# A change to a kernel

A Trainium2 kernel in Tile for eight cores. Each change is traced through the code before it is run; then its result is given, and at the end why.

## The inputs

From the reference program:

~~~python
D_MODEL = 1024
BATCH = 1
SEQ = 512
DEPTH = 2
POOL_WINDOWS = (2, 4, 8, 16)
N_POOL_GROUPS = len(POOL_WINDOWS)
POOL_WIDTH = D_MODEL
POOL_GROUP = POOL_WIDTH // N_POOL_GROUPS
SSD_EXPAND = 2
SSD_INNER = SSD_EXPAND * D_MODEL
SSD_HEAD_DIM = 64
SSD_HEADS = SSD_INNER // SSD_HEAD_DIM
SSD_GROUPS = 4
SSD_HEADS_PER_GROUP = SSD_HEADS // SSD_GROUPS
SSD_STATE = 128
SSD_CONV = 5
SSD_CHUNK = 128
SSD_CONV_CH = SSD_INNER + 2 * SSD_GROUPS * SSD_STATE
N_BRANCHES = 2
D_FF = 2816
FFN_CONV = 3
ALPHA = (2 * DEPTH) ** 0.25
BETA = (8 * DEPTH) ** -0.25
LN_EPS = 1e-5
RMS_EPS = 1e-5
IN_SPLITS = (POOL_WIDTH, POOL_WIDTH + SSD_INNER, POOL_WIDTH + SSD_INNER + SSD_CONV_CH,
             POOL_WIDTH + SSD_INNER + SSD_CONV_CH + 2 * SSD_HEADS)
IN_COLS = IN_SPLITS[-1] + N_BRANCHES * D_MODEL
kernel_name = 'hybrid_pool_ssd_convffn_encoder'
_drawn_inputs = setup_float32
def setup_float32(seed: int = 0) -> dict:
    key = jax.random.key(0)
    ks = jax.random.split(key, 21)
    nrm = lambda k, shp, sc: jax.random.normal(k, shp, jnp.float32) * sc
    L = DEPTH
    dt0 = jnp.exp(jax.random.uniform(ks[8], (L, 2, SSD_HEADS), jnp.float32,
                                     np.log(1e-3), np.log(1e-1)))
    return {
        'x': nrm(ks[0], (BATCH, SEQ, D_MODEL), 1.0),
        'w_in': nrm(ks[1], (L, D_MODEL, IN_COLS), D_MODEL ** -0.5),
        'pool_w': nrm(ks[2], (L, N_POOL_GROUPS, POOL_GROUP, POOL_GROUP), POOL_GROUP ** -0.5),
        'pool_scale': 1.0 + nrm(ks[3], (L, POOL_WIDTH), 0.02),
        'ssd_conv_w': nrm(ks[4], (L, SSD_CONV, SSD_CONV_CH), SSD_CONV ** -0.5),
        'ssd_conv_b': nrm(ks[5], (L, SSD_CONV_CH), 0.02),
        'a_log': jnp.log(jax.random.uniform(ks[6], (L, 2, SSD_HEADS), jnp.float32, 1.0, 16.0)),
        'dt_bias': dt0 + jnp.log(-jnp.expm1(-dt0)),
        'd_skip': 1.0 + nrm(ks[7], (L, SSD_HEADS), 0.02),
        'ssd_norm_g': 1.0 + nrm(ks[9], (L, SSD_INNER), 0.02),
        'w_ssd_proj': nrm(ks[10], (L, SSD_INNER, D_MODEL), SSD_INNER ** -0.5),
        'w_out': nrm(ks[11], (L, D_MODEL, D_MODEL), BETA * D_MODEL ** -0.5),
        'ln1_g': 1.0 + nrm(ks[12], (L, D_MODEL), 0.02),
        'ln1_b': nrm(ks[13], (L, D_MODEL), 0.02),
        'w_up': nrm(ks[14], (L, D_MODEL, 2 * D_FF), D_MODEL ** -0.5),
        'ffn_conv_w': nrm(ks[15], (L, FFN_CONV, 2 * D_FF), FFN_CONV ** -0.5),
        'ffn_conv_b': nrm(ks[16], (L, 2 * D_FF), 0.02),
        'w_down': nrm(ks[17], (L, D_FF, D_MODEL), BETA * D_FF ** -0.5),
        'ln2_g': 1.0 + nrm(ks[18], (L, D_MODEL), 0.02),
        'ln2_b': nrm(ks[19], (L, D_MODEL), 0.02),
    }
def setup_float32(seed=0):
    import zlib
    import numpy as np
    out = dict(_drawn_inputs(seed))
    spreads = {}
    factors = {'pool_scale': 8.0,
     'ssd_conv_b': 6.519,
     'd_skip': 8.0,
     'ssd_norm_g': 8.0,
     'ffn_conv_b': 6.077}
    for name, (base, spread) in spreads.items():
        noise = np.random.default_rng([zlib.crc32(name.encode()), seed]).standard_normal(out[name].shape)
        drawn = base * np.exp(spread * noise) if base else spread * noise
        out[name] = __import__('jax').numpy.asarray(drawn.astype(out[name].dtype))
    for name, factor in factors.items():
        out[name] = (out[name] * factor).astype(out[name].dtype)
    return out
def setup_inputs():
    return {k: jnp.asarray(v).astype(jnp.bfloat16) for k, v in setup_float32(0).items()}
~~~

## The kernel

This version passes the check below. Parts that the changes do not touch are left out, as marked.

~~~python
import numpy as np
import ml_dtypes
import concourse.bass as bass
from contextlib import ExitStack
from concourse import mybir
BF = mybir.dt.bfloat16
F32 = mybir.dt.float32
AF = mybir.ActivationFunctionType
OP = mybir.AluOpType
GROUPS = [list(range(8))]
L = 2
D = 1024
# ... lines 13 to 44 left out
def _consts():
    k = np.arange(128)
    ident = np.eye(128)
# ... lines 48 to 55 left out
A_PS = 18
NA = 19
# ... lines 58 to 61 left out
NB = 72
def kernel(tc, ins, outs):
# ... lines 64 to 66 left out
    ctab = nc.inline_tensor(_consts(), name="const_tab")
    V, S, G, T, SP = nc.vector, nc.scalar, nc.gpsimd, nc.tensor, nc.sync
    with ExitStack() as es:
        cp = es.enter_context(tc.sbuf_pool(name="const", bufs=1))
        wp = es.enter_context(tc.sbuf_pool(name="wts", bufs=1))
        ap = es.enter_context(tc.sbuf_pool(name="acts", bufs=1))
        tp = es.enter_context(tc.sbuf_pool(name="tmp", bufs=2))
        pmm = es.enter_context(tc.psum_pool(name="pmm", bufs=2))
        pw = es.enter_context(tc.psum_pool(name="pw", bufs=2))
        py = es.enter_context(tc.psum_pool(name="py", bufs=1))
        psm = es.enter_context(tc.psum_pool(name="psm", bufs=1))
        pf = es.enter_context(tc.psum_pool(name="pf", bufs=1))
        def mmp(shape, dt=F32, name="mmp"):
            return pmm.tile(shape, dt, name=name, tag="mm")
        def wps(shape, dt=F32, name="wps"):
            return pw.tile(shape, dt, name=name, tag="w")
        def sps(shape, dt=F32, name="sps"):
            return psm.tile(shape, dt, name=name, tag="s")
        def fps_(shape, dt=F32, name="fil"):
            return pf.tile(shape, dt, name=name, tag="f")
        def yps(t, shape, name):
            return py.tile(shape, F32, name=name, tag=f"y{t}")
        x_tok = ap.tile([128, 4, D], BF, name="x_tok", tag="bl")
# ... lines 90 to 96 stand in the diff
        tri = (tf, tb)
        strict = (sf, sb)
# ... lines 99 to 104 stand in the diff
        dtb = cp.tile([128, L, 8], BF, name="dtb")
        alg = cp.tile([128, L, 8], BF, name="alg")
        dsr = cp.tile([128, L * 4], BF, name="dsr")
        dcol = cp.tile([128, L, 2], F32, name="dcol")
        cw, cb_ = ins["ssd_conv_w"], ins["ssd_conv_b"]
        c0 = pid * 256
        cB = 2048 + pid * 128
        def load_early_rows():
            G.dma_start(out=rowsA[A_CWB : A_CWB + 5, :, :], in_=cw[:, :, bass.ds(cB, 128)].rearrange("l k c -> k l c"))
            G.dma_start(out=rowsA[A_CBB : A_CBB + 1, :, :], in_=cb_[:, bass.ds(cB, 128)].unsqueeze(0))
            for t in range(2):
                G.dma_start(
                    out=rowsA[A_CW + 5 * t : A_CW + 5 * t + 5, :, :],
                    in_=cw[:, :, bass.ds(c0 + 128 * t, 128)].rearrange("l k c -> k l c"),
                )
# ... lines 120 to 133 stand in the diff
            for r, n in ((B_L1G, "ln1_g"), (B_L1B, "ln1_b"), (B_L2G, "ln2_g"), (B_L2B, "ln2_b")):
                SP.dma_start(out=rowsB[r : r + 8, :, :], in_=ins[n][:, :].rearrange("l (k c) -> k l c", c=128))
            for gv in range(2):
                fo_ = pid * 352 + 2816 * gv
                fw, fb = ins["ffn_conv_w"], ins["ffn_conv_b"]
                for j in range(2):
                    r = B_FW + 6 * gv + 3 * j
                    SP.dma_start(
                        out=rowsB[r : r + 3, :, :], in_=fw[:, :, bass.ds(fo_ + 128 * j, 128)].rearrange("l k c -> k l c")
                    )
                r = B_FW2 + 3 * gv
                SP.dma_start(out=rowsB[r : r + 3, :, 0:96], in_=fw[:, :, bass.ds(fo_ + 256, 96)].rearrange("l k c -> k l c"))
                r = B_FB + 2 * gv
                SP.dma_start(out=rowsB[r : r + 2, :, :], in_=fb[:, bass.ds(fo_, 256)].rearrange("l (k c) -> k l c", c=128))
                r = B_FB2 + gv
                SP.dma_start(out=rowsB[r : r + 1, :, 0:96], in_=fb[:, bass.ds(fo_ + 256, 96)].unsqueeze(0))
# ... lines 150 to 153 left out
        colsA = cp.tile([128, L, NA], F32, name="colsA")
        colsB = cp.tile([128, L, NB], F32, name="colsB")
        nega = cp.tile([128, L, 8], F32, name="nega")
        w_in = ins["w_in"]
        def alloc_in(l):
            return dict(
                dt=wp.tile([128, 8, 64], BF, name=f"wdt{l}", tag="wdt"),
                B=wp.tile([128, 8, 128], BF, name=f"wB{l}", tag="wB"),
                xs=wp.tile([128, 8, 256], BF, name=f"wxs{l}", tag="wxs"),
                z=wp.tile([128, 8, 256], BF, name=f"wz{l}", tag="wz"),
                p=wp.tile([128, 8, 128], BF, name=f"wpl{l}", tag="wpl"),
                g0=wp.tile([128, 8, 128], BF, name=f"wg0{l}", tag="wg0"),
                g1=wp.tile([128, 8, 128], BF, name=f"wg1{l}", tag="wg1"),
                pm=wp.tile([128, 2, 128], BF, name=f"wpm{l}", tag="wpm"),
            )
# ... lines 169 to 177 stand in the diff
                ld("g0", 6208 + pid * 128, 128),
                ld("p", pid * 128, 128),
                SP.dma_start(out=w["pm"][:], in_=ins["pool_w"][l, 0, :, :].rearrange("(k p) c -> p k c", p=128)),
            ]
        def load_ssd(l):
            ws = wp.tile([128, 16, D], BF, name=f"wssd{l}", tag="wssd")
            r = []
            for q in range(8):
                r.append(
                    SP.dma_start(
                        out=ws[:, 2 * q : 2 * q + 2, :],
                        in_=ins["w_ssd_proj"][l, 256 * q : 256 * q + 256, :].rearrange("(k p) c -> p k c", p=128),
# ... lines 190 to 192 left out
        def load_out(l):
            wo = wp.tile([128, 8, D], BF, name=f"wout{l}", tag="wout")
            r = []
            for q in range(4):
                r.append(
# ... lines 198 to 203 left out
        def load_ffn(l):
            wu = wp.tile([128, 2, 8, 352], BF, name=f"wup{l}", tag="wup")
            wd = wp.tile([128, 3, D], BF, name=f"wdn{l}", tag="wdn")
            r = []
            for gv in range(2):
                r.append(
                    SP.dma_start(
                        out=wu[:, gv, :, :],
                        in_=ins["w_up"][l, :, bass.ds(pid * 352 + 2816 * gv, 352)].rearrange("(k p) c -> p k c", p=128),
                    )
                )
            r.append(SP.dma_start(out=wd[:, 0:2, :], in_=ins["w_down"][l, 0:256, :].rearrange("(k p) c -> p k c", p=128)))
            r.append(SP.dma_start(out=wd[0:96, 2, :], in_=ins["w_down"][l, 256:352, :]))
            return wu, wd, r
        def gate(loads, inst):
            for ld in loads:
                tc.add_manual_dep(
                    ld.ins,
                    inst.ins.name,
                    mybir.DependencyInfo(mybir.DependencyClass.Sync, mybir.DependencyReason.DATA),
                    reason="meter",
                )
        win = alloc_in(0)
        load_early_rows()
        load_in(0, win)
        SP.dma_start(out=ptb[:], in_=ptab[bass.ds(pid, 1), :, :].rearrange("o p (n c) -> (o p) n c", n=4))
# ... lines 230 to 232 left out
        pend, pend2 = ls, lo_
        def new_xT(nm):
            return ap.tile([128, 8, 512], BF, name=nm, tag="xT")
        xT = new_xT("xTi")
        for i in range(4):
            for q in range(2):
                ps = mmp([128, 4, 128], BF, name="xtp")
                for d in range(4):
                    T.transpose(ps[:, d, :], x_tok[:, i, 512 * q + 128 * d : 512 * q + 128 * d + 128], ident)
# ... lines 242 to 248 stand in the diff
            o = 0
            for base, w in parts:
# ... lines 251 to 257 stand in the diff
            ps = wps([128, NA], BF, name="rowsT")
# ... lines 259 to 268 stand in the diff
            for n, r in enumerate((B_L1G, B_L1B, B_L2G, B_L2B)):
                order(G.tensor_copy(lnx[:, n, :, :], colsB[:, l, r : r + 8].unsqueeze(2).to_broadcast([128, 8, 64])), after)
            return lnx
        def expand_ng(l, after):
            ngx = ap.tile([128, 2, 8, 64], BF, name=f"ngx{l}", tag="ngx")
            for t in range(2):
                order(
                    G.tensor_copy(
                        ngx[:, t, :, :], colsB[:, l, B_NG + t : B_NG + 16 : 2].unsqueeze(2).to_broadcast([128, 8, 64])
                    ),
                    after,
                )
            return ngx
        def cA(l, r):
            return colsA[:, l, r : r + 1]
        def cB_(l, r, w=128):
            return colsB[0:w, l, r : r + 1]
        def rhs_x(d):
            return xT[:, d, :]
        def in_half(ps, w, k0, h):
            lo, hi = HALF[h]
            first = None
            for d in range(8):
                last = T.matmul(
                    ps[:, lo:hi], w[:, d, k0 : k0 + 128], xT[:, d, lo:hi], start=(h == 0 and d == 0), stop=(d == 7),
# ... lines 294 to 297 left out
        def in_tile(w, k0, nm, alloc=mmp):
            ps = alloc([128, 512], name=nm)
            first, _ = in_half(ps, w, k0, 0)
            in_half(ps, w, k0, 1)
            return ps, first
        def table(func, *after):
            inst = S.activation(junk[:], eps[:], func)
# ... lines 305 to 325 stand in the diff
            return (eng or V).scalar_tensor_tensor(dst, th[:], 1.0, xh, OP.add, OP.mult)
        def conv_pe(ps, n, pc, dst):
            cin = tp.tile([128, 512], BF, name="cin", tag="cin", bufs=3)
            ci = S.copy(cin[:], ps[:])
            T.matmul(
                pc[:], dgc[:, 6 * n + 5, :], ones1.unsqueeze(1).to_broadcast([128, 4, 128]), start=True, stop=False,
                skip_group_check=True,
            )
            for k in (2, 0, 1, 3, 4):
                sft = k - 2
                a, b = ((-sft, 512), (0, 512 + sft)) if sft < 0 else ((0, 512 - sft), (sft, 512))
                T.matmul(
                    pc[:, a[0] : a[1]], dgc[:, 6 * n + k, :], cin[:, b[0] : b[1]], start=False, stop=(k == 4),
# ... lines 339 to 342 left out
        def warm(t, n):
            wt = fps_([128, 256], name="warm")
            for _ in range(n):
                T.matmul(wt[:], ident, t[:].rearrange("p d c -> p (d c)"), start=True, stop=True)
        def layer_norm(which, n, srcs, xo, lnx, splits, sfx, nwarm, last):
            gx, bx = lnx[:, 2 * which, :, 0:n], lnx[:, 2 * which + 1, :, 0:n]
            def tl(nm):
                return tp.tile([128, 8, n], BF, name=nm, tag=nm + sfx, bufs=1)
# ... lines 351 to 353 left out
            ds = [(8 // nd * q, 8 // nd * (q + 1)) for q in range(nd)]
# ... lines 355 to 375 left out
            si = S.activation(sd[:], var[:], AF.Sqrt, bias=eps[:])
            if last is not None:
                last(si)
            rs = tp.tile([128, n], F32, name="rs", tag="rs" + sfx, bufs=1)
            V.reciprocal(rs[:], sd[:])
            xn = ap.tile([128, 8, n], BF, name="xn", tag="xn" + sfx)
            for a, b in splits:
                V.tensor_tensor(
                    cg[:, :, a:b], cg[:, :, a:b], rs[:, a:b].unsqueeze(1).to_broadcast([128, 8, b - a]), OP.mult
                )
                V.tensor_tensor(xn[:, :, a:b], cg[:, :, a:b], bx[:, :, a:b], OP.add)
            return xn
        def allgather(xT, pieces):
            with tc.collective(
                replica_groups=GROUPS, shared_outs=[xT[:, :, lo:hi] for lo, hi, _ in pieces], sems=len(pieces)
            ) as cc:
                for k, (lo, hi, src) in enumerate(pieces):
                    i = cc.remote_dma_broadcast_einops(
                        xT[:, :, lo:hi], src, remote_sem=cc.sems[k], repeat="R p d f -> S p d (R f)"
# ... lines 395 to 401 stand in the diff
            return al
        ex = ap.tile([128, 16, 4], F32, name="ex", tag="ex")
        V.memset(ex[:], 0.0)
        for l in range(L):
            xo, _ = slice_x("xo", [(0, 32), (256, 32)])
            dps = sps([128, 4, 64], name="dps")
            def dt_tile(i):
                for d in range(8):
                    m = T.matmul(
                        dps[:, i, :], xT[:, d, 128 * i : 128 * i + 128], win["dt"][:, d, :],
# ... lines 412 to 414 left out
            psB = fps_([128, 512], name="psB")
            psX = [mmp([128, 512], name=f"psX{t}") for t in range(2)]
            if l == 0:
                for i in range(4):
                    last_dps = dt_tile(i)
                first_mm, _ = in_half(psB, win["B"], 0, 0)
# ... lines 421 to 445 left out
            dtv = tp.tile([128, 4, 2, 4], F32, name="dtv", tag="dtv")
# ... lines 447 to 458 left out
            T.matmul(cum[:, 2:4, :, :].rearrange("p d i h -> p i d h"), ones1, adt[:], start=True, stop=True)
            cumS = tp.tile([128, 4, 4, 4], F32, name="cumS", tag="cumS")
# ... lines 461 to 464 left out
            V.tensor_tensor(ex[:, 2:8:5, :], ex[:, 1:7:5, :], tof[:, 1:3, :], OP.add)
            V.tensor_tensor(ex[:, 8:14:5, :], ex[:, 9:15:5, :], tob[:, 1:3, :], OP.add)
            V.tensor_tensor(ex[:, 3:4, :], ex[:, 2:3, :], tof[:, 2:3, :], OP.add)
            V.tensor_tensor(ex[:, 12:13, :], ex[:, 13:14, :], tob[:, 1:2, :], OP.add)
            fac = tp.tile([128, 16, 4], F32, name="fac", tag="fac")
            S.activation(fac[:], ex[:], AF.Exp)
            for c in range(4):
                V.tensor_tensor(
                    fac[:, 5 * c : 4 * c + 4, :], fac[:, 5 * c : 4 * c + 4, :],
                    dtv[:, c, 0:1, :].to_broadcast([128, 4 - c, 4]), OP.mult,
                )
                if c:
                    V.tensor_tensor(
# ... lines 478 to 490 stand in the diff
                    G.tensor_tensor(
                        bl[:, c, dr, :, :], strict[dr].unsqueeze(1).to_broadcast([128, 4, 128]),
                        adt[:, c, dr, :].unsqueeze(2).to_broadcast([128, 4, 128]), OP.mult,
                    )
            for c in range(2):
                for dr in range(2):
# ... lines 497 to 506 stand in the diff
            ]
            zs = ap.tile([128, 2, 512], BF, name="zs", tag="zs")
            def z_tile(t, alloc, after):
                ps, f = in_tile(win["z"], 128 * t, "psZ", alloc)
                if after is not None:
                    order(f, after)
                th = tp.tile([128, 512], F32, name="th", tag="cacc", bufs=4)
# ... lines 514 to 519 stand in the diff
                for h in range(4):
                    for dr in range(2):
                        T.matmul(
                            wp_[:, h, :], bl[:, c, dr, h, :], tri[dr], start=(h == 0 and dr == 0),
                            stop=(h == 3 and dr == 1), skip_group_check=True,
                        )
                S.activation(Wd[:, c, :, :], wp_[:], AF.Exp)
            ef = ap.tile([128, 2, 2, 512], BF, name="ef", tag="ef")
            for dr in range(2):
                c_lo, c_hi = (1, 4) if dr == 0 else (0, 3)
                for t in range(2):
                    ep = wps([128, 512], name="efp")
                    for c in range(c_lo, c_hi):
                        T.matmul(
                            ep[:, 128 * c : 128 * c + 128],
                            adx[:, c, dr, 2 * t : 2 * t + 2, :].rearrange("p h q -> p (h q)"),
                            tri[dr],
                            start=True,
# ... lines 538 to 580 stand in the diff
            H = [ap.tile([128, 2, 256], BF, name=f"H{j}", tag=f"H{j}") for j in range(4)]
            for j in (1, 2, 3, 0):
                sp_ = wps([128, 2, 256], name="stp")
                for dr in range(2):
                    srcs = range(0, j) if dr == 0 else range(j + 1, 4)
                    for n, c in enumerate(srcs):
                        T.matmul(
                            sp_[:, dr, :], tokB[:, c, :], xv[c][:, j, :, :].rearrange("p h q -> p (h q)"),
# ... lines 589 to 591 left out
                S.copy(H[j][:, lo:hi, :], sp_[:, lo:hi, :])
            sc = ap.tile([128, 2, 4, 128], BF, name="sc", tag="sc")
            for dr in range(2):
                V.tensor_tensor(sc[:, dr, :, :], scs[:], tri[dr].unsqueeze(1).to_broadcast([128, 4, 128]), OP.mult)
            MT = ap.tile([128, 2, 4, 4, 128], BF, name="MT", tag="bl")
            for c in range(4):
                for dr in range(2):
                    (G if c == 3 else V).tensor_tensor(
                        MT[:, dr, c, :, :], Wd[:, c, :, :], sc[:, dr, c, :].unsqueeze(1).to_broadcast([128, 4, 128]), OP.mult
                    )
            dg = tp.tile([128, 2, 128], BF, name="dg", tag="dg")
            for t in range(2):
                V.tensor_scalar(dg[:, t, :], ident, dcol[:, l, t : t + 1], None, OP.mult)
            yt = [yps(t, [128, 512], f"y{t}") for t in range(2)]
            yo = ap.tile([128, 2, 2, 512], BF, name="yo", tag="adx")
            vv = [ap.tile([128, 512], BF, name=f"vv{t}", tag=f"vv{t}") for t in range(2)]
            vT = [ap.tile([128, 8, 64], BF, name=f"vT{t}", tag=f"vT{t}") for t in range(2)]
# ... lines 609 to 618 stand in the diff
                T.matmul(yt[t][:], dg[:, t, :], xsT[t][:], start=True, stop=False, skip_group_check=True)
            for t in range(2):
                for c in range(4):
                    sl = slice(128 * c, 128 * c + 128)
                    for dr in range(2):
                        for hh in range(2):
                            h = 2 * t + hh
                            lhs = xv[c][:, c, h, :] if dr == 0 else xb[c][:, h, :]
                            T.matmul(
                                yt[t][64 * hh : 64 * hh + 64, sl], lhs, MT[:, dr, c, h, :],
                                start=False, stop=False, skip_group_check=True,
                            )
            uo = ap.tile([128, 512], BF, name="uo", tag="own")
# ... lines 632 to 648 stand in the diff
                    last_yi = T.matmul(yt[t][:, fs], ident, yo[:, dr, t, fs], start=False, stop=(dr == 1), skip_group_check=True)
                last_vv = V.scalar_tensor_tensor(vv[t][:], yt[t][:], 0.5, zs[:, t, :], OP.mult, OP.mult)
            with tc.collective(replica_groups=GROUPS, shared_outs=[t[:] for t in vT], sems=2) as cc:
                for t in range(2):
                    i = cc.remote_dma_broadcast_einops(
                        vT[t][:].rearrange("p r (h f) -> p r h f", h=2), vv[t][:], remote_sem=cc.sems[t],
# ... lines 655 to 661 stand in the diff
                    T.matmul(
                        qps[:, i, :], ul[:, bass.ds(grp * 2 + t, 1), 128 * i : 128 * i + 128].rearrange("p o f -> p (o f)"),
                        win["pm"][:, t, :], start=(t == 0), stop=(t == 1),
# ... lines 665 to 670 stand in the diff
                    pps[:, 128 * i : 128 * i + 128], q[:, i, :], ptb[:, i, 8:136], start=(i == 0), stop=False,
                    skip_group_check=True,
                )
            for i in range(4):
                if i > 0:
                    T.matmul(
                        pps[:, 128 * i - 8 : 128 * i], q[:, i, :], ptb[:, i, 0:8], start=False, stop=True, skip_group_check=True
                    )
                if i < 3:
                    T.matmul(
# ... lines 681 to 707 stand in the diff
            pg = [tp.tile([128, 8, 64], BF, name="pg", tag="pg", bufs=3) for _ in range(4)]
            first_so = None
            for g in range(4):
                for kk in range(4):
                    k = 4 * g + kk
                    for d in range(8):
                        m = T.matmul(
                            so[g][:, d, :], wssd[:, k, 128 * d : 128 * d + 128], vg[:, kk % 2, 2 * g + kk // 2, :],
                            start=(kk == 0 and d == 0), stop=(kk == 3), skip_group_check=True,
                        )
                        first_so = first_so or m
                if g == 0:
                    for n in range(4):
                        for t in range(2):
                            for j in range(2):
                                T.matmul(
# ... lines 724 to 733 left out
                if g == 1:
                    for n in range(4):
                        for j in range(2):
                            T.matmul(
                                rsb[:, n, :], rsh[:, j, n : n + 1].to_broadcast([64, 128]), ident[0:64, 0:64],
                                start=(n == 0 and j == 0), stop=(j == 1), skip_group_check=True,
                            )
                    rsS = tp.tile([128, 4, 64], F32, name="rsS", tag="rsS", bufs=1)
                    S.copy(rsS[:], rsb[:])
            for g in range(4):
                for q in range(1 if g < 3 else 2):
                    ds = slice(0, 8) if g < 3 else slice(4 * q, 4 * q + 4)
                    nd = ds.stop - ds.start
                    V.tensor_tensor(
                        pg[g][:, ds, :], so[g][:, ds, :], rsS[:, g, :].unsqueeze(1).to_broadcast([128, nd, 64]), OP.mult
                    )
                    if g:
# ... lines 751 to 757 stand in the diff
                for k in range(8):
                    for d in range(4):
                        T.matmul(
                            mix[q][:, d, :], wout[:, k, 512 * q + 128 * d : 512 * q + 128 * d + 128], mg[k // 4][:, k % 4, :],
                            start=(k == 0 and d == 0), stop=(k == 7), skip_group_check=True,
# ... lines 763 to 776 stand in the diff
            pu = []
            for j in range(3):
                if j < 2:
                    pu.append([alloc_u[j]([128, 512], name="psU") for _ in range(2)])
                else:
                    pu.append([yps(q, [128, 512], "psU") for q in range(2)])
            last_mm = [None]
            def up(j, h):
# ... lines 785 to 787 left out
                for gv in range(2):
                    for d in range(8):
                        m = T.matmul(
                            pu[j][gv][:w, lo:hi], wup[:, gv, d, o : o + w], xT[:, d, lo:hi],
# ... lines 792 to 797 left out
                for gv in range(2):
                    ps = pu[j][gv]
# ... lines 800 to 826 left out
            def exchange(h):
                with tc.collective(
                    replica_groups=GROUPS, shared_outs=[rc[h][:, :, 4 * p : 4 * p + 4, :] for p in range(2)], sems=2
                ) as cc:
                    for p in range(2):
                        dst = rc[h][:, :, 4 * p : 4 * p + 4, :]
                        i = cc.remote_dma_broadcast_einops(
                            dst, dn[h][:, 4 * p : 4 * p + 4, :], remote_sem=cc.sems[p], rearrange="R p d (S f) -> S p R d f"
# ... lines 835 to 896 left out
            for h in range(2):
# ... lines 898 to 900 left out
                if l + 1 < L:
                    allgather(nxT, [(lo, hi, xn[h][:])])
                else:
                    fa = wp.tile([n, 8, 1024], BF, name=f"fa{h}", tag=("wout", "wssd")[h])
                    with tc.collective(replica_groups=GROUPS, shared_outs=[fa[:]], sems=1) as cc:
                        fo = ap.tile([n, 8, 128], BF, name=f"fo{h}", tag=("ef", "adx")[h])
                        fps = wps([n, 8, 128], BF, name="fps")
                        for d in range(8):
                            T.transpose(fps[:, d, :], xn[h][:, d, :], ident)
                        V.tensor_copy(fo[:], fps[:])
                        i = cc.remote_dma_broadcast_einops(
                            fa[:], fo[:].rearrange("p d c -> p (d c)"), remote_sem=cc.sems[0], repeat="R p f -> S p R f"
                        )
                        cc.wait_inc(cc.sems[0], i, acquire=[fa[:]])
                    SP.dma_start(out=out[0, lo:hi, :].rearrange("(r p) f -> p r f", p=n), in_=fa[:])
            if l + 1 < L:
                xT = nxT
                win = nxt
                wssd, ls = load_ssd(l + 1)
                wout, lo_ = load_out(l + 1)
# ... lines 921 to 924 stand in the diff
~~~

## The check

Each version is built for the chip and then run in the instruction-level simulator with its race detector on. The run must end, and the outputs must be finite and agree with the reference within bounds. A version can fail by a data race, a semaphore race, a deadlock, NaN or inf, wrong values, a read of memory that it has not written, or a refusal by the build. The simulator fills memory that was never written with NaN and refuses most reads of bytes that still belong to an earlier tile. Tile gives a tile its slot at its first write; tiles of one tag take their slots in the order in which the code first writes them, while other ready work may be reordered; a deadlock over slots is found when the kernel is built. The race detector takes semaphore waits and drains, with what follows from them, as order. Queue order serves between TensorE's matmuls and transposes, except in the row-tile case below; on another engine it does not order a compute instruction's write after an earlier compute instruction's read, whatever the distance. It also counts as data races, when nothing orders them, two engines on one PSUM bank and 32-partition quadrant, reads included; two matmuls from different row tiles of one tiling mode into one bank and quadrant; and two Pool instructions in which different Q7 cores both read or both write the same 16 partitions, the cores being counted from each operand's start partition. A wait on an engine's compute instruction covers its earlier compute instructions. Most reads of SBUF or PSUM bytes last written under another tensor's name are refused, padding included.

## Change 1, to the kernel above

~~~diff
--- before.py
+++ after.py
@@ -90,7 +90,7 @@
         cst = cp.tile([128, 8, 128], BF, name="cst")
         S.dma_start(out=cst[:, 0, :], in_=ctab[:, 0:128])
         for i in range(4):
-            SP.dma_start(out=x_tok[:, i, :], in_=ins["x"][0, 128 * i : 128 * i + 128, :])
+            (S if i % 2 else SP).dma_start(out=x_tok[:, i, :], in_=ins["x"][0, 128 * i : 128 * i + 128, :])
         pid = nc.partition_id()
         grp = pid // 2
         ident, tf, tb, sf, sb, ones1, onesD, onesG = [cst[:, i, :] for i in range(8)]
@@ -99,6 +99,7 @@
         eps = cp.tile([128, 1], F32, name="eps")
         junk = cp.tile([128, 1], F32, name="junk")
         V.memset(eps[:], EPS)
+        S.activation(junk[:], eps[:], AF.Exp)
         rowsA = cp.tile([NA, L, 128], BF, name="rowsA")
         rowsB = cp.tile([NB, L, 128], BF, name="rowsB")
         V.memset(rowsB[:], 0.0)
@@ -120,14 +121,16 @@
             G.dma_start(
                 out=rowsA[A_CB : A_CB + 2, :, :], in_=cb_[:, bass.ds(c0, 256)].rearrange("l (k c) -> k l c", c=128)
             )
-            S.dma_start(out=rowsA[A_PS : A_PS + 1, :, :], in_=ins["pool_scale"][:, :].unsqueeze(0))
-            S.dma_start(out=cst[:, 1:8, :], in_=ctab[:, 128:1024].rearrange("p (n c) -> p n c", n=7))
-            S.dma_start(out=dtb[:], in_=ins["dt_bias"][:, :, :].rearrange("l d h -> (l d h)").partition_broadcast(128))
-            S.dma_start(out=alg[:], in_=ins["a_log"][:, :, :].rearrange("l d h -> (l d h)").partition_broadcast(128))
-            S.dma_start(out=dsr[:], in_=ins["d_skip"][:, :].rearrange("l h -> (l h)").partition_broadcast(128))
+        def finish_rows():
             dv = dsr[:].rearrange("p (l h) -> p l h", l=L)
             V.tensor_copy(dcol[0:64, :, :], dv[0:64, :, 0:4:2])
             V.tensor_copy(dcol[64:128, :, :], dv[64:128, :, 1:4:2])
+        def load_small():
+            SP.dma_start(out=rowsA[A_PS : A_PS + 1, :, :], in_=ins["pool_scale"][:, :].unsqueeze(0))
+            SP.dma_start(out=cst[:, 1:8, :], in_=ctab[:, 128:1024].rearrange("p (n c) -> p n c", n=7))
+            SP.dma_start(out=dtb[:], in_=ins["dt_bias"][:, :, :].rearrange("l d h -> (l d h)").partition_broadcast(128))
+            SP.dma_start(out=alg[:], in_=ins["a_log"][:, :, :].rearrange("l d h -> (l d h)").partition_broadcast(128))
+            SP.dma_start(out=dsr[:], in_=ins["d_skip"][:, :].rearrange("l h -> (l h)").partition_broadcast(128))
         ptb = cp.tile([128, 4, 144], BF, name="ptb")
         def load_late_rows():
             SP.dma_start(out=rowsB[B_NG : B_NG + 16, :, :], in_=ins["ssd_norm_g"][:, :].rearrange("l (k c) -> k l c", c=128))
@@ -169,9 +172,13 @@
         def load_in(l, w):
             def ld(k, off, n):
                 return SP.dma_start(out=w[k][:], in_=w_in[l, :, bass.ds(off, n)].rearrange("(k p) c -> p k c", p=128))
-            return [
+            r = [
                 SP.dma_start(out=w["dt"][:], in_=w_in[l, :, 6144:6208].rearrange("(k p) c -> p k c", p=128)),
                 ld("B", 3072 + cB, 128),
+            ]
+            if l == 0:
+                load_small()
+            return r + [
                 ld("xs", 3072 + c0, 256),
                 ld("z", 1024 + c0, 256),
                 ld("g1", 7232 + pid * 128, 128),
@@ -242,7 +249,12 @@
                 if q == 0:
                     V.tensor_copy(xT[:, 4 * q : 4 * q + 4, 128 * i : 128 * i + 128], ps[:])
                 else:
-                    S.copy(xT[:, 4 * q : 4 * q + 4, 128 * i : 128 * i + 128], ps[:])
+                    last_xcp = S.copy(xT[:, 4 * q : 4 * q + 4, 128 * i : 128 * i + 128], ps[:])
+        def order(inst, a):
+            tc.add_manual_dep(
+                inst.ins, a.ins.name,
+                mybir.DependencyInfo(mybir.DependencyClass.NoSync, mybir.DependencyReason.DATA), reason="act table order",
+            )
         def slice_x(nm, parts):
             n = sum(p[1] for p in parts)
             t = ap.tile([128, 8, n], BF, name=nm, tag=f"xo{n}")
@@ -251,7 +263,8 @@
                 i = V.tensor_copy(t[:, :, o : o + w], xT[:, :, bass.ds(base + pid * w, w)])
                 o += w
             return t, i
-        S.activation(nega[:], alg[:], AF.Exp)
+        finish_rows()
+        order(S.activation(nega[:], alg[:], AF.Exp), last_xcp)
         V.tensor_scalar(nega[:], nega[:], -1.0, None, OP.mult)
         rowsT = []
         for l in range(L):
@@ -259,10 +272,10 @@
             rowsT.append(T.transpose(ps[:], rowsA[:, l, :], ident[0:NA, 0:NA]))
             V.tensor_scalar(colsA[:, l, 0:A_PS], ps[:, 0:A_PS], 0.5, None, OP.mult)
             V.tensor_copy(colsA[:, l, A_PS:NA], ps[:, A_PS:NA])
-        def late_cols(after_pe, after_v):
+        def late_cols(after_v):
             for l in range(L):
                 ps = sps([128, NB], BF, name="rowsT2")
-                order(T.transpose(ps[:], rowsB[:, l, :], ident[0:NB, 0:NB]), after_pe)
+                T.transpose(ps[:], rowsB[:, l, :], ident[0:NB, 0:NB])
                 order(V.tensor_copy(colsB[:, l, :], ps[:]), after_v)
         def expand_ln(l, after):
             lnx = ap.tile([128, 4, 8, 64], BF, name=f"lnx{l}", tag="lnx")
@@ -305,21 +318,20 @@
             for a in after:
                 order(inst, a)
             return inst
-        def order(inst, a):
-            tc.add_manual_dep(
-                inst.ins, a.ins.name,
-                mybir.DependencyInfo(mybir.DependencyClass.NoSync, mybir.DependencyReason.DATA), reason="act table order",
-            )
         def build_diags(l, eng, after=None):
             dgc = ap.tile([128, 18, 128], BF, name=f"dgc{l}", tag="dgc")
             for n, (w, b) in enumerate(((A_CWB, A_CBB), (A_CW, A_CB), (A_CW + 5, A_CB + 1))):
                 for k in range(6):
                     col = w + k if k < 5 else b
-                    i = eng.tensor_scalar(dgc[:, 6 * n + k, :], ident, colsA[:, l, col : col + 1], None, OP.mult)
+                    e = eng or (S if n else V)
+                    if e is S:
+                        i = S.activation(dgc[:, 6 * n + k, :], ident, AF.Copy, scale=colsA[:, l, col : col + 1])
+                    else:
+                        i = e.tensor_scalar(dgc[:, 6 * n + k, :], ident, colsA[:, l, col : col + 1], None, OP.mult)
                     if after is not None:
                         order(i, after)
             return dgc
-        dgc = build_diags(0, V)
+        dgc = build_diags(0, None)
         def silu_from_half(xh, dst, eng=None):
             th = tp.tile([128, 512], F32, name="th", tag="cacc", bufs=4)
             S.activation(th[:], xh, AF.Tanh)
@@ -395,7 +407,7 @@
                     )
                     cc.wait_inc(cc.sems[k], i, acquire=[xT[:, :, lo:hi]])
         def pair_gather(src, nm):
-            al = ap.tile([128, 8, 512], BF, name=nm, tag="agb")
+            al = (ap if nm == "bcA" else wp).tile([128, 8, 512], BF, name=nm, tag="agb" if nm == "bcA" else "wup")
             with tc.collective(replica_groups=GROUPS, shared_outs=[al[:]], sems=1) as cc:
                 i = cc.remote_dma_broadcast_einops(al[:], src[:], remote_sem=cc.sems[0], repeat="R p f -> S p R f")
                 cc.wait_inc(cc.sems[0], i, acquire=[al[:]])
@@ -478,13 +490,14 @@
                         fac[:, 4 * c : 5 * c, :], fac[:, 4 * c : 5 * c, :],
                         dtv[:, c, 1:2, :].to_broadcast([128, c, 4]), OP.mult,
                     )
-            bcT = [ap.tile([128, 512], BF, name=f"bcT{n}", tag=f"bcT{n}") for n in range(2)]
             own = ap.tile([128, 512], BF, name="own", tag="own")
             xsT = [ap.tile([128, 512], BF, name=f"xsT{n}", tag=f"xsT{n}") for n in range(2)]
             ci, own_i = conv_pe(psB, 0, yps(0, [128, 512], "cpsB"), own[:])
             order(exp_ld, ci)
             gate(pend, own_i)
             al = pair_gather(own, "bcA")
+            def bc(n, sl):
+                return al[:, bass.ds(grp + 4 * n, 1), sl].rearrange("p o f -> p (o f)")
             bl = ap.tile([128, 4, 2, 4, 128], BF, name="bl", tag="bl")
             for c in (2, 3):
                 for dr in range(2):
@@ -497,10 +510,13 @@
                     for h in range(4):
                         V.tensor_scalar(bl[:, c, dr, h, :], strict[dr], adt[:, c, dr, h : h + 1], None, OP.mult)
             adx = ap.tile([128, 4, 2, 4, 64], BF, name="adx", tag="adx")
-            G.tensor_copy(
+            adx_i = G.tensor_copy(
                 adx[:].rearrange("p i d h q -> p (i d h) q"),
                 adt[:].rearrange("p i d h -> p (i d h)").unsqueeze(2).to_broadcast([128, 32, 64]),
             )
+            if l == 0:
+                late_cols(own_i)
+            ngx = expand_ng(l, adx_i)
             xsi = [
                 conv_pe(psX[t], 1 + t, sps([128, 512], name="cpsX") if t == 0 else yps(1, [128, 512], "cpsX"), xsT[t][:])[1]
                 for t in range(2)
@@ -514,6 +530,31 @@
                 S.activation(th[:], ps[:], AF.Tanh, scale=0.5)
                 return V.scalar_tensor_tensor(zs[:, t, :], th[:], 1.0, ps[:], OP.add, OP.mult)
             zsi = [z_tile(0, mmp, None)]
+            tokx = ap.tile([128, 4, 256], BF, name="tokx", tag="tokx")
+            tokB = ap.tile([128, 4, 128], BF, name="tokB", tag="tokB")
+            xv = [ap.tile([128, 4, 4, 64], BF, name=f"xv{c}", tag=f"xv{c}") for c in range(4)]
+            xb = [ap.tile([128, 4, 64], BF, name=f"xb{c}", tag=f"xb{c}") for c in range(4)]
+            tps = wps([128, 4, 256], BF, name="tps")
+            for g in range(2):
+                for c in (2 * g, 2 * g + 1):
+                    for t in range(2):
+                        T.transpose(tps[:, c, 128 * t : 128 * t + 128], xsT[t][:, 128 * c : 128 * c + 128], ident)
+                S.copy(tokx[:, 2 * g : 2 * g + 2, :], tps[:, 2 * g : 2 * g + 2, :])
+            for c in range(4):
+                xh = tokx[:, c, :].rearrange("p (h q) -> p h q", h=4)
+                gj = (c + 2) % 4
+                for js in ([slice(0, gj), slice(gj + 1, 4)] if 0 < gj < 3 else [slice(0, 3) if gj == 3 else slice(1, 4)]):
+                    nj = js.stop - js.start
+                    V.tensor_tensor(
+                        xv[c][:, js, :, :],
+                        xh.unsqueeze(1).to_broadcast([128, nj, 4, 64]),
+                        fac[:, 4 * c + js.start : 4 * c + js.stop, :].unsqueeze(3).to_broadcast([128, nj, 4, 64]),
+                        OP.mult,
+                    )
+                G.tensor_tensor(
+                    xv[c][:, gj, :, :], xh, fac[:, 4 * c + gj, :].unsqueeze(2).to_broadcast([128, 4, 64]), OP.mult
+                )
+                last_xb = G.tensor_tensor(xb[c][:], xh, dtv[:, c, 1, :].unsqueeze(2).to_broadcast([128, 4, 64]), OP.mult)
             Wd = ap.tile([128, 4, 4, 128], BF, name="Wd", tag="Wd")
             for c in range(4):
                 wp_ = wps([128, 4, 128], name="wdec")
@@ -538,43 +579,14 @@
                             stop=True,
                         )
                     S.activation(ef[:, dr, t, 128 * c_lo : 128 * c_hi], ep[:, 128 * c_lo : 128 * c_hi], AF.Exp)
-            tokx = ap.tile([128, 4, 256], BF, name="tokx", tag="tokx")
-            tokB = ap.tile([128, 4, 128], BF, name="tokB", tag="tokB")
-            xv = [ap.tile([128, 4, 4, 64], BF, name=f"xv{c}", tag=f"xv{c}") for c in range(4)]
-            xb = [ap.tile([128, 4, 64], BF, name=f"xb{c}", tag=f"xb{c}") for c in range(4)]
-            tps = wps([128, 4, 256], BF, name="tps")
-            for g in range(2):
-                for c in (2 * g, 2 * g + 1):
-                    for t in range(2):
-                        T.transpose(tps[:, c, 128 * t : 128 * t + 128], xsT[t][:, 128 * c : 128 * c + 128], ident)
-                S.copy(tokx[:, 2 * g : 2 * g + 2, :], tps[:, 2 * g : 2 * g + 2, :])
-            for c in range(4):
-                xh = tokx[:, c, :].rearrange("p (h q) -> p h q", h=4)
-                gj = (c + 2) % 4
-                for js in ([slice(0, gj), slice(gj + 1, 4)] if 0 < gj < 3 else [slice(0, 3) if gj == 3 else slice(1, 4)]):
-                    nj = js.stop - js.start
-                    V.tensor_tensor(
-                        xv[c][:, js, :, :],
-                        xh.unsqueeze(1).to_broadcast([128, nj, 4, 64]),
-                        fac[:, 4 * c + js.start : 4 * c + js.stop, :].unsqueeze(3).to_broadcast([128, nj, 4, 64]),
-                        OP.mult,
-                    )
-                G.tensor_tensor(
-                    xv[c][:, gj, :, :], xh, fac[:, 4 * c + gj, :].unsqueeze(2).to_broadcast([128, 4, 64]), OP.mult
-                )
-                last_xb = G.tensor_tensor(xb[c][:], xh, dtv[:, c, 1, :].unsqueeze(2).to_broadcast([128, 4, 64]), OP.mult)
-            bcc = [
-                V.tensor_copy(bcT[n][:], al[:, bass.ds(grp + 4 * n, 1), :].rearrange("p o f -> p (o f)")) for n in range(2)
-            ]
-            for i in zsi:
-                order(i, bcc[1])
             scp = wps([128, 4, 128], name="scp")
             tpb = wps([128, 4, 128], BF, name="tpb")
             for c in range(4):
                 sl = slice(128 * c, 128 * c + 128)
-                T.matmul(scp[:, c, :], bcT[0][:, sl], bcT[1][:, sl], start=True, stop=True)
+                T.matmul(scp[:, c, :], bc(0, sl), bc(1, sl), start=True, stop=True)
             for c in range(4):
-                last_tps = T.transpose(tpb[:, c, :], bcT[0][:, 128 * c : 128 * c + 128], ident)
+                last_tps = T.transpose(tpb[:, c, :], bc(0, slice(128 * c, 128 * c + 128)), ident)
+            zsi.append(z_tile(1, mmp, last_tps))
             scs = tp.tile([128, 4, 128], BF, name="scs", tag="cin", bufs=3)
             S.copy(scs[:], scp[:])
             S.copy(tokB[:], tpb[:])
@@ -609,10 +621,10 @@
             for t in range(2):
                 for dr in range(2):
                     c_lo, c_hi = (1, 4) if dr == 0 else (0, 3)
-                    op = wps([128, 512], name="yoff")
+                    op = mmp([128, 512], name="yoff")
                     for c in range(c_lo, c_hi):
                         sl = slice(128 * c, 128 * c + 128)
-                        T.matmul(op[:, sl], H[c][:, dr, 128 * t : 128 * t + 128], bcT[1][:, sl], start=True, stop=True)
+                        T.matmul(op[:, sl], H[c][:, dr, 128 * t : 128 * t + 128], bc(1, sl), start=True, stop=True)
                     fs = slice(128 * c_lo, 128 * c_hi)
                     last_yo = V.tensor_tensor(yo[:, dr, t, fs], op[:, fs], ef[:, dr, t, fs], OP.mult)
             for t in range(2):
@@ -632,17 +644,6 @@
             ps, _ = in_tile(win["p"], 0, "psP", fps_)
             S.copy(uo[:], ps[:])
             ul = pair_gather(uo, "plA")
-            z_tile(1, mmp, last_tps)
-            gs = ap.tile([128, 2, 512], BF, name="gs", tag="gs")
-            gt = []
-            for n, k in enumerate(("g1", "g0")):
-                ps, f = in_tile(win[k], 0, "psG", fps_)
-                order(f, last_tps)
-                th = tp.tile([128, 512], F32, name="th", tag="cacc", bufs=4)
-                ti = S.activation(th[:], ps[:], AF.Tanh, scale=0.5)
-                g = gs[:, 0, :] if n == 0 else tp.tile([128, 512], BF, name="g0s", tag="g0s", bufs=1)[:]
-                G.tensor_scalar(g, th[:], 0.5, 0.5, OP.mult, OP.add)
-                gt.append(g)
             for t in range(2):
                 for dr in range(2):
                     fs = slice(128, 512) if dr == 0 else slice(0, 384)
@@ -655,7 +656,6 @@
                         rearrange="R p (h S f) -> S p R h f", sizes={"h": 2, "f": 32}
                     )
                     cc.wait_inc(cc.sems[t], i, acquire=[vT[t][:]])
-            sq_load = table(AF.Sqrt, ti)
             qps = fps_([128, 4, 128], name="qps")
             for i in range(4):
                 for t in range(2):
@@ -665,6 +665,18 @@
                     )
             q = tp.tile([128, 4, 128], BF, name="q", tag="q", bufs=1)
             S.copy(q[:], qps[:])
+            gs = ap.tile([128, 2, 512], BF, name="gs", tag="gs")
+            gt = []
+            def gate_tile(n, k):
+                ps, f = in_tile(win[k], 0, "psG", mmp)
+                order(f, last_yi)
+                th = tp.tile([128, 512], F32, name="th", tag="cacc", bufs=4)
+                ti = S.activation(th[:], ps[:], AF.Tanh, scale=0.5)
+                g = gs[:, 0, :] if n == 0 else tp.tile([128, 512], BF, name="g0s", tag="g0s", bufs=1)[:]
+                G.tensor_scalar(g, th[:], 0.5, 0.5, OP.mult, OP.add)
+                gt.append(g)
+                return ti
+            gate_tile(0, "g1")
             pps = fps_([128, 512], name="pps")
             for i in range(4):
                 T.matmul(
@@ -681,27 +693,26 @@
                         pps[:, 128 * i + 128 : 128 * i + 136], q[:, i, :], ptb[:, i, 136:144], start=False, stop=True,
                         skip_group_check=True,
                     )
+            ti = gate_tile(1, "g0")
             pp = tp.tile([128, 512], BF, name="pp", tag="pp", bufs=1)
-            S.activation(pp[:], pps[:], AF.Copy, scale=cA(l, A_PS))
+            pp_i = S.activation(pp[:], pps[:], AF.Copy, scale=cA(l, A_PS))
             gs_fin = V.tensor_tensor(gs[:, 1, :], pp[:], gt[1], OP.mult)
+            sq_load = table(AF.Sqrt, ti, pp_i)
             gT = ap.tile([128, 8, 2, 64], BF, name="gT", tag="gT")
             with tc.collective(replica_groups=GROUPS, shared_outs=[gT[:]], sems=1) as cc:
                 (r,) = cc.sems
                 i = cc.remote_dma_broadcast_einops(gT[:].rearrange("p r k (h f) -> p r k h f", h=2), gs[:], remote_sem=r, rearrange="R p k (h S f) -> S p R k h f", sizes={"h": 2, "f": 32})
                 cc.wait_inc(r, i, acquire=[gT[:]])
-            if l == 0:
-                late_cols(last_yi, last_yo)
-            ngx = expand_ng(l, last_xb)
-            lnx = expand_ln(l, last_xb)
+            lnx = expand_ln(l, gs_fin)
             vg = tp.tile([128, 2, 8, 64], BF, name="vg", tag="vg", bufs=1)
             sqv = []
             for t in range(2):
                 vg_i = V.tensor_tensor(vg[:, t, :, :], vT[t][:], ngx[:, t, :, :], OP.mult)
-                order(gs_fin, vg_i)
+                if t == 0:
+                    gate(pend2, vg_i)
                 s2 = ap.tile([128, 8, 64], BF, name="sqv", tag=f"vv{t}")
                 order(S.activation(s2[:], vT[t][:], AF.Square), sq_load)
                 sqv.append(s2)
-            gate(pend2, vg_i)
             so = [yps(g, [128, 8, 64], f"so{g}") if g < 2 else wps([128, 8, 64], name=f"so{g}") for g in range(4)]
             ssq = sps([64, 4], name="ssq")
             rsb = fps_([128, 4, 64], name="rsb")
@@ -751,7 +762,7 @@
                         V.tensor_tensor(pg[g][:, ds, :], pg[g][:, ds, :], pg[g - 1][:, ds, :], OP.add)
             mg = [tp.tile([128, 4, 64], BF, name=f"mg{q}", tag=f"mg{q}", bufs=1) for q in range(2)]
             for q in range(2):
-                V.tensor_tensor(mg[q][:], pg[3][:, 4 * q : 4 * q + 4, :], gT[:, 4 * q : 4 * q + 4, 0, :], OP.mult)
+                mg_i = V.tensor_tensor(mg[q][:], pg[3][:, 4 * q : 4 * q + 4, :], gT[:, 4 * q : 4 * q + 4, 0, :], OP.mult)
                 V.tensor_tensor(mg[q][:], mg[q][:], gT[:, 4 * q : 4 * q + 4, 1, :], OP.add)
             mix = [mmp([128, 4, 64], name=f"mix{q}") for q in range(2)]
             for q in range(2):
@@ -763,14 +774,14 @@
                         )
             if l == 0:
                 wup, wdn, lf = load_ffn(0)
-                gate(lf, first_so)
-            else:
-                gate(lf, first_so)
+            gate(lf, mg_i)
             xn = layer_norm(
                 0, 64, [m[:] for m in mix], xo, lnx, [(0, 32), (32, 64)], "m", 34, lambda si: table(AF.Gelu, si)
             )
             xT = new_xT("xTm")
             allgather(xT, [(0, 256, xn[:, :, 0:32]), (256, 512, xn[:, :, 32:64])])
+            if l + 1 < L:
+                nxt_dgc = build_diags(l + 1, G)
             hT = [ap.tile([128, 512], BF, name=f"hT{j}", tag=f"xv{j}") for j in range(3)]
             first_up = None
             alloc_u = (mmp, wps, None)
@@ -921,4 +932,4 @@
                 wup, wdn, lf = load_ffn(l + 1)
                 gate(ls[0:3], first_up)
                 pend, pend2 = ls[3:], lo_
-                dgc = build_diags(l + 1, G, vg_i)
+                dgc = nxt_dgc
~~~

### Trace

1. Hunks in order.
 - The `x_tok` loads alternate between the S and SP queues.
 - A warm-up `S.activation(junk[:], eps[:], AF.Exp)` is added.
 - The small loads move to SP in `load_small`; the `dcol` copies move to `finish_rows`.
 - `load_in` calls `load_small` when `l == 0`.
 - `order` is defined earlier, and `last_xcp` is recorded.
 - `finish_rows()` now precedes the `nega` activation.
 - `late_cols` loses its PE ordering.
 - `build_diags` may use S.
 - `pair_gather` puts "plA" in pool `wp`, tag "wup"; "bcA" stays in "agb".
 - `bcT` goes; `bc(n, sl)` reads `al` directly.
 - `late_cols` and `expand_ng` move up.
 - The `tokx`/`xv`/`xb` block moves before `Wd`, and z tile 1 moves earlier.
 - `yoff` takes tag "mm".
 - The gate tiles move after `qps` and use tag "mm"; `sq_load` follows them.
 - `gate(pend2, ...)` moves to t == 0; `mg_i` is recorded.
 - `gate(lf, mg_i)` replaces `first_so` in both layers.
 - `build_diags(l + 1, G)` moves up, and its result is taken at the layer end.

2. Early loads. Are `cst`, `dtb`, `alg` and `dsr` written before their readers? `load_in(0, win)` calls `load_small()`, which writes them under the same names. That call precedes the transposes, `finish_rows()` and the `nega` activation in the code. `cst[:, 0, :]` still comes from the first S load. The pieces are disjoint: index 0, then 1 to 7. Tile derives the DMA waits from these accesses.

3. Warm-up: `eps` is set by `V.memset(eps[:], EPS)` on the line above, and `junk` is only an output. `order(S.activation(nega...), last_xcp)` joins two S instructions in code order, and `last_xcp` is set when q == 1 on every i, so the name exists.

4. `build_diags(0, None)`: n = 0 takes V, n = 1 and 2 take S. The S form is Copy with a `[128,1]` F32 scale, and the Trainium skill states that ScalarE takes per-partition pointer operands for scale. `colsA` is written in the rowsT loop before the call. Indices 6n + k run from 0 to 17 of 18. Legal. For layer 1, `build_diags(1, G)` writes tag "dgc" during layer 0 after the allgather; dgc0's last readers are layer 0's `conv_pe` matmuls, earlier in the chain. That slot frees.

5. `bc`: `al[:, bass.ds(grp + 4 * n, 1), sl]` has shape [128,1,128], rearranged to [128,128]. With grp from 0 to 3, indices run from 0 to 7 of 8. Its writer is the bcA collective, with `acquire=[al[:]]`. The old `ul[:, bass.ds(grp * 2 + t, 1), ...]` operand had the same form on TensorE. Does `bc` outlive its bytes? Last use is `yoff`; bcA is now the only user shown of tag "agb", and layer 1's bcA is written after layer 0's `yoff` in code order. Its slot becomes free without any dependence on later work.

6. Moved block: `tokx` reads `xsT`, written by `conv_pe` just above; `fac` and `dtv` are earlier. `tps` takes a "w" slot, then the four `wdec` and four `efp` tiles rotate through two slots, each read by S before reuse. `late_cols(own_i)` takes tag "s" before `cpsX`; its two transposes are each read by a V copy, and `own_i` is earlier. `ngx` then reads `colsB`, written there. The call that loads `rowsB` is on lines left out.

7. Tag "mm" (2 slots): psX0, psX1, psZ0, psZ1, four `yoff`, psG twice, `mix` twice. Every reader precedes the next but one write in code order. The psG matmul is ordered after `last_yi`, which depends on `yo`, made from the earlier `yoff` tiles; no loop arises. Tag "f", on the printed lines: psB, psP, qps, pps, rsb, each consumed before the next is written. The names `ti`, `pp_i`, `gs_fin` and `adx_i` are all set before use.

8. Tag "wup" in `wp`, where `bufs=1`. Size: `wup` is 2·8·352·2 = 11264 bytes per partition, plA is 8·512·2 = 8192 bytes, so the slot does not grow. The order of first writes, run by hand:
 - layer 0: plA0, by `pair_gather(uo, "plA")`;
 - layer 0 after `mix`: wup0, by `load_ffn(0)`;
 - layer 0 end: wup1, by `wup, wdn, lf = load_ffn(l + 1)`;
 - layer 1: plA1, by `pair_gather`.

9. First trips. plA0's readers are the `qps` matmuls. wup0's load then waits for those readers and for layer 0's `mg_i`. `mg_i` needs `gT`, hence `gs`, `pp`, `pps`, `q` and `qps`, all finished without wup0. Layer 0 therefore goes through, and wup0 frees after the `up` matmuls. wup1 is next for the slot.

10. Can wup1 be written before plA1? Its loads are the `lf` returned at the layer end. In layer 1, `gate(lf, mg_i)` adds a Sync edge from layer 1's `mg_i` to each of them. `mg_i` reads pg[3] and `gT`. Layer 1's `gT` is broadcast from `gs[:]`, whose second half is `gs_fin`, from `pp`, from `pps`, from `q`, from `qps`, whose matmuls read `ul`, which is plA1. So wup1's first write waits for plA1's data.

11. Can plA1 be written? First writes of one tag go in code order, so plA1 comes after wup1. With one slot it also needs wup1's readers to finish: `wup[:, gv, d, o : o + w]` in layer 1's `up`, which reads the `xT` gathered from the `xn` that layer_norm makes out of `mix`. That too lies behind plA1. The cycle is wup1 load → mg_i(1) → gT(1) → q(1) → plA1 → slot of wup1.

12. Would dropping the manual gate from the argument break the cycle? If wup1 loaded early, plA1 would still wait for the `up` matmuls of layer 1, which need `mg`, which needs plA1. The cycle remains. A second slot would break it, but `wp` is opened with `bufs=1` and neither tile call passes `bufs`. The old code held plA in "agb", where the printed code shows only the two gathers taking turns, and had no such loop.

13. The remaining places: `gate(pend2, vg_i)` holds the wout loads to vg(t = 0), which needs `vT` and `ngx` only. The removed `order(gs_fin, vg_i)` was a NoSync ordering on V, and data order between the tiles stays with Tile. These add no competing failure.

14. Weighing: the fault is certain under code-order slot allocation and does not depend on timing; it would be met while the kernel is built, ahead of any run. What could soften it is only a builder that let plA1 overtake the gated wup1, which goes against the order of first writes within a tag. The forecast is a deadlock over the single "wup" slot in layer 1.

Verdict before the run: it deadlocks (chance of passing: 10 in 100).

### Result

The version deadlocked.

~~~text
concourse.bass_interp.DeadlockException: Deadlock detected!
Core 0, ins I-1613, InstDMACopy from kernel.py::205 deadlocked waiting for instruction I-2175, InstTensorTensor from kernel.py::710 to complete in instruction I-1613
Core 0, ins I-1614, InstDMACopy from kernel.py::205 deadlocked waiting for instruction I-2175, InstTensorTensor from kernel.py::710 to complete in instruction I-1614
Core 0, ins I-1619, InstDMACopy from kernel.py::217 deadlocked waiting for instruction I-2365, InstTensorTensor from kernel.py::765 to complete in instruction I-1619
Core 0, ins I-1620, InstDMACopy from kernel.py::217 deadlocked waiting for instruction I-2365, InstTensorTensor from kernel.py::765 to complete in instruction I-1620
Core 0, ins I-1620, InstDMACopy from kernel.py::217 deadlocked waiting for instruction I-1619, InstDMACopy from kernel.py::217 to start in instruction I-1620
Core 0, ins I-1621, InstDMACopy from kernel.py::222 deadlocked waiting for instruction I-2365, InstTensorTensor from kernel.py::765 to complete in instruction I-1621
Core 0, ins I-1622, InstDMACopy from kernel.py::223 deadlocked waiting for instruction I-2365, InstTensorTensor from kernel.py::765 to complete in instruction I-1622
Core 0, ins I-2080, InstRemoteDMABroadcastHostgenTriggerAnt from kernels/tile_own_b1416
~~~

## Trying a fix

Steps 10 and 11 found this fault: the line 217, 222 and 223 loads are layer 1's `load_ffn`, I-2365 is its `mg_i`, and cut-off I-2080 is likely plA1's broadcast. The repair must make plA1's first write precede wup1's, keeping shared tag and gate.

~~~diff
--- before.py
+++ after.py
@@ -773,6 +773,5 @@
                             start=(k == 0 and d == 0), stop=(k == 7), skip_group_check=True,
                         )
-            if l == 0:
-                wup, wdn, lf = load_ffn(0)
+            wup, wdn, lf = load_ffn(l)
             gate(lf, mg_i)
             xn = layer_norm(
@@ -930,5 +929,4 @@
                 wssd, ls = load_ssd(l + 1)
                 wout, lo_ = load_out(l + 1)
-                wup, wdn, lf = load_ffn(l + 1)
                 gate(ls[0:3], first_up)
                 pend, pend2 = ls[3:], lo_
~~~

The slot order becomes plA0, wup0, plA1, wup1. plA1 waits only for layer 0's `up` matmuls, and wup1 for the `qps` reads and an earlier `mg_i`, so the loop is gone. No space is added. The deadlock may have hidden a race or a slot loop among the moved PSUM tiles or the left-out loads; none shows in the printed code, so a pass is likelier than not. Chance of passing: 77 in 100.

The patched version passed the check.

The pass confirms that the new order of first writes removes the deadlock; it tests no moved hunk alone, and the patched version was not run on a chip. The patch cures the fault. It gives up only the place of the loads at layer 0's end, where `gate(lf, mg_i)` held them anyway. "plA1 waits only for layer 0's `up` matmuls" holds for the slot alone: its broadcast also needs `uo`. Returning `plA` to "agb" is another place to mend (not run).

## Why change 1 failed

The deciding rule, stated with the check, is that tiles of one tag are first written in the order in which the code writes them. A load issued a layer early therefore takes its turn before the next layer's gather, even while a gate still holds it.

Before change 1, `plA` used "agb", where the printed code shows it taking turns with `bcA` alone, so the early load met no such neighbour.

On a chip. The build stops while the instructions are being ordered, so no program exists and nothing reaches a chip.

The trace in hindsight. The forecast was right, by the right cause. Steps 8, 10 and 11 decided it.

Step 12's "A second slot would break it" can hold only with the gate dropped as well, or moved to work that does not need `plA1`. For the code as printed it is false: first writes still go in code order, so `plA1` would wait for the gated `wup1`, whose gate needs `plA1` (not run).

Step 7's list of "mm" is short: `alloc_u = (mmp, wps, None)` adds two `psU` tiles per layer and `psD` four more, eight `xtp` tiles come before the layers, and tag "f" also holds `psDf` and `fsum`. The verdict does not rest on these.

Step 13's loads held by `vg_i` appear in the message, likely as followers. Step 6 rested on left-out lines for the call that loads `rowsB`. The message confirms the gated loads; the patched version settles that moving them suffices.

To carry over. When a tile moves into a tag that another tile already uses, list the tag's first writes in code order over all layers, including loads issued a layer early, and check that no earlier write is gated on work that needs a later one. Check also, where a later tile must take an earlier tile's slot, that no reader of the earlier tile needs the later one; by step 12 that alone closes the loop here.
